# A change to a kernel

A Trainium2 kernel in raw Bass. Each change is traced through the code before it is run; then its result is given, and at the end why.

## The inputs

From the reference program:

~~~python
D_MODEL = 1024
BATCH = 1
SEQ = 512
DEPTH = 2
HEAD_DIM = 64
ATTN_Q_HEADS = D_MODEL // (2 * HEAD_DIM)
ATTN_KV_HEADS = max(1, ATTN_Q_HEADS // 4)
RET_HEADS = D_MODEL // (2 * HEAD_DIM)
ATTN_WIDTH = ATTN_Q_HEADS * HEAD_DIM
KV_WIDTH = ATTN_KV_HEADS * HEAD_DIM
RET_WIDTH = RET_HEADS * HEAD_DIM
MIX_WIDTH = ATTN_WIDTH + RET_WIDTH
IN_SPLITS = (ATTN_WIDTH,
             ATTN_WIDTH + KV_WIDTH,
             ATTN_WIDTH + 2 * KV_WIDTH,
             ATTN_WIDTH + 2 * KV_WIDTH + RET_WIDTH,
             ATTN_WIDTH + 2 * KV_WIDTH + 2 * RET_WIDTH,
             ATTN_WIDTH + 2 * KV_WIDTH + 3 * RET_WIDTH)
IN_WIDTH = ATTN_WIDTH + 2 * KV_WIDTH + 4 * RET_WIDTH
WINDOW = 128
ATTN_BLOCK = 128
RET_CHUNK = 128
ROPE_THETA = 10000.0
RET_THETA = 10000.0
D_FF = ((8 * D_MODEL // 3 + 127) // 128) * 128
LN_EPS = 1e-5
GN_EPS = 1e-6
DEEPNORM_ALPHA = (2 * DEPTH) ** 0.25
DEEPNORM_BETA = (8 * DEPTH) ** -0.25
DEPTH_2 = 1
N_META = 16
A_HEADS = 4
A_DK = 64
def setup_inputs(seed=0):
    out = dict(first_inputs(seed))
    for name, value in second_inputs(seed + 1).items():
        if name != "x":
            out[name + "_2"] = value
    return out
def setup_inputs(seed=0):
    import zlib
    import numpy as np
    out = dict(_drawn_inputs(seed))
    spreads = {}
    factors = {'attn_sinks': 8.0,
     'ffn1_norm_2': 4.47,
     'a_q_norm_2': 5.986,
     'a_k_norm_2': 6.563,
     'a_subln_2': 7.926,
     'b_kv_norm_2': 8.0,
     'b_q_norm_2': 8.0,
     'ffn2_norm_2': 8.0}
    for name, (base, spread) in spreads.items():
        noise = np.random.default_rng([zlib.crc32(name.encode()), seed]).standard_normal(out[name].shape)
        drawn = base * np.exp(spread * noise) if base else spread * noise
        out[name] = __import__('jax').numpy.asarray(drawn.astype(out[name].dtype))
    for name, factor in factors.items():
        out[name] = (out[name] * factor).astype(out[name].dtype)
    return out
~~~

## The kernel

This version passes the check below. Parts that the changes do not touch are left out, as marked.

~~~python
from contextlib import ExitStack
import numpy as np
import concourse.bass as bass
from concourse import mybir
F32 = mybir.dt.float32
F32R = mybir.dt.float32r
ALU = mybir.AluOpType
ACT = mybir.ActivationFunctionType
AX = mybir.AxisListType
P = 128
BIG = 1.0e30
SEQ = 512
META = 16
LEN = META + SEQ
# ... lines 15 to 17 left out
HALF = LEN // 2
D = 1024
KT = D // P
DEPTH = 2
D_FF = 2816
FT = D_FF // P
# ... lines 24 to 51 left out
    def at(self, key):
        return self.sem, self.value[key]
    def inc(self, key):
        assert self.keys[self.told] == key, (self.keys[self.told], key)
        self.told += 1
        return self.sem, self.by
# ... lines 58 to 60 left out
    def inc(self):
        self.count += 1
        return self.sem, 1
    def done(self):
        return self.sem, self.count
# ... lines 66 to 68 left out
    def wait_ge(self, sem, value):
        if self.seen.get(id(sem), 0) < value:
            self.seen[id(sem)] = value
            self.eng.wait_ge(sem, value)
def pieces(matrix, col_tile, tiles, first=0):
# ... lines 74 to 78 left out
        at = min(range(count + 1 - n), key=lambda a: (max(age[a:a + n]), a))
# ... lines 80 to 83 left out
def weight_plan():
    plan, first = [], {}
    def ffn(name, gate, up, down):
        first[name] = len(plan)
# ... lines 88 to 93 left out
        first[name] = len(plan)
# ... lines 95 to 118 left out
def build(nc, t):
    ctx = ExitStack()
    with ctx:
        sb = lambda name, shape, dt=F32: ctx.enter_context(nc.sbuf_tensor(name, shape, dt))
# ... lines 123 to 125 left out
        def signal(name, keys, by=1):
            keys = list(keys)
            if name not in sems:
                sems[name] = [ctx.enter_context(nc.semaphore(name)), 0]
            sem, base = sems[name]
            sems[name][1] += by * len(keys)
            return Signal(sem, base, keys, by)
        act_own = Own(ctx.enter_context(nc.semaphore("act_own")))
        dve_own = Own(ctx.enter_context(nc.semaphore("dve_own")))
        pool_own = Own(ctx.enter_context(nc.semaphore("pool_own")))
        x = sb("x", [P, KT, LEN])
        x_hi = sb("x_hi", [P, KT, LEN], F32R)
        x_lo = sb("x_lo", [P, KT, LEN], F32R)
# ... lines 139 to 141 left out
        hid = [sb(f"hid{i}", [P, LEN]) for i in range(2)]
        z_sum = sb("z_sum", [P, LEN])
# ... lines 144 to 157 left out
        def gain(name, k=0, n=1):
            return gains[:, gain_at[name] + k:gain_at[name] + k + n]
# ... lines 160 to 167 left out
        w_used = signal("w_used", everything)
# ... lines 169 to 171 left out
        def act_split(until):
            while turn["act"] <= min(until, len(plan) - 1):
                u = turn["act"]
                turn["act"] += 1
                n, r, s = plan[u][3] * P, u % RAW_SLOTS, u % SPLIT_SLOTS
                act.wait_ge(*loaded[r].at(u))
                if u >= SPLIT_SLOTS:
                    act.wait_ge(*w_used.at(u - SPLIT_SLOTS))
                nc.scalar.copy(w_hi[s][:, 0:n], w_raw[r][:, 0:n]).then_inc(*w_high.inc(u))
        def dve_split(until):
            while turn["dve"] <= min(until, len(plan) - 1):
# ... lines 183 to 188 left out
                nc.vector.tensor_tensor(
                    w_lo[s][:, 0:n], w_raw[r][:, 0:n], w_hi[s][:, 0:n].bitcast(F32),
                    ALU.subtract).then_inc(*w_low_dve.inc(u))
        def pool_split(until):
            while turn["pool"] <= min(until, len(plan) - 1):
# ... lines 194 to 199 left out
                nc.gpsimd.tensor_tensor(
                    w_lo[s][:, 0:n], w_raw[r][:, 0:n], w_hi[s][:, 0:n].bitcast(F32),
                    ALU.subtract).then_inc(*w_low_pool.inc(u))
# ... lines 203 to 216 left out
        def pe_piece(u, outs, operand, first, final, ks=None):
# ... lines 218 to 234 left out
        def outs_of(bank, wide, cut=None, part=None):
            if wide:
                both = [(psum[:, bank, 0:HALF], slice(0, HALF)),
                        (psum[:, bank + 1, 0:HALF], slice(HALF, LEN))]
                return both if part is None else [both[part]]
            a, b = ((META, LEN), (META, cut), (cut, LEN))[0 if part is None else part + 1]
            return [(psum[:, bank, a - META:b - META], slice(a, b))]
        def x_operand(entry, part):
            last = entry.parts[-1] if part is None else part
            def operand(k):
                return x_hi[:, k, :], x_lo[:, k, :], entry.hi(k, last), entry.lo(k, last)
            return operand
        def pe_group(u0, wide, banks, entry, tiles=GROUP):
            entry.pe_begin()
            for part in entry.parts if len(entry.parts) > 1 else [None]:
                for k in range(KT):
                    for i in range(tiles):
                        outs = outs_of(banks[i], wide, entry.cut, part)
# ... lines 253 to 260 stand in the diff
            bank = lambda i: (i % gap) * width
            cols = slice(0, LEN) if wide else TOK
# ... lines 263 to 268 stand in the diff
            h_low = signal("h_low", range(FT))
            last_bank = (bank(n_up + KT - 1), 1 if wide else 5)
            view = halves if wide else (lambda tile: tile)
            product = two_halves if wide else (lambda b: psum[:, b, :])
            def held(i):
# ... lines 274 to 279 stand in the diff
            def hidden(k):
                return h_hi[:, k, :], h_lo[:, k, :], h_high.at(k), h_low.at(k)
            def ffn_pe():
                for i in range(group):
                    pe_wait_banks(held(i))
                pe_group(u0, wide, [bank(i) for i in range(group)], entry, group)
                for i in range(group, n_up):
# ... lines 287 to 289 left out
                    pe_piece(u0 + i, outs_of(bank(i), wide), x_operand(entry, None),
                             True, True).then_inc(*w_used.inc(u0 + i))
                for m in range(KT - 1):
                    pe_wait_banks(held(n_up + m))
                    for p in range(3):
                        u = u_down + 3 * m + p
                        pe_piece(u, outs_of(bank(n_up + m), wide), hidden, p == 0,
                                 p == 2).then_inc(*w_used.inc(u))
                        leave.pe_after(m, p)
                u = u_down + 3 * (KT - 1)
                pe_wait_banks(held(n_up + KT - 1))
                outs = outs_of(last_bank[0], wide, leave.cut, 0)
# ... lines 302 to 306 left out
                outs = outs_of(last_bank[1] - (1 if wide else 0), wide, leave.cut, 1)
# ... lines 308 to 310 left out
                done.then_inc(*w_used.inc(u))
                pe_piece(u + 1, outs, hidden, False, False).then_inc(*w_used.inc(u + 1))
                pe_piece(u + 2, outs, hidden, False, True).then_inc(*w_used.inc(u + 2))
            def ffn_act():
                for s in range(n_up + 3 * KT - 2):
                    act_split(u0 + s + AHEAD)
                    if prepare and s == 15:
                        prepare.act()
# ... lines 319 to 325 stand in the diff
                        nc.scalar.activation(view(hid[f % 2][:, cols]), product(bank(2 * f)),
                                             ACT.Silu).then_inc(*silu.inc(f))
                    if 2 <= s <= n_up and s % 2 == 0:
                        act.wait_ge(*gated.at(f - 1))
                        nc.scalar.copy(h_hi[:, f - 1, cols],
                                       hid[(f - 1) % 2][:, cols]).then_inc(*h_high.inc(f - 1))
                    if s > n_up:
                        leave.act_after(*divmod(s - n_up, 3))
            def ffn_dve():
                for s in range(n_up + 3 * KT - 2):
                    f = s // 2
                    if s > n_up and (s - n_up) % 3 == 0:
                        leave.dve_before((s - n_up) // 3, bank)
                    dve_split(u0 + s + AHEAD)
                    if prepare and s in (11, 16):
                        prepare.dve((s - 11) // 5)
                    if 2 <= s <= n_up and s % 2 == 0:
# ... lines 343 to 350 stand in the diff
                        nc.vector.tensor_tensor(
# ... lines 352 to 357 stand in the diff
            leave.last_bank = last_bank
            leave.u_down = u_down
            leave.n_up, leave.bank = n_up, bank
            ffn_pe()
            ffn_act()
            ffn_dve()
            if prepare:
                prepare.pool()
            pool_split(u0 + n_up + 3 * KT - 1)
            sp_load(u0 + n_up + 3 * KT - 1)
            for i in range(n_up + KT - gap, n_up + KT - 1):
                for b in range(width):
                    left[bank(i) + b] = [leave.z.at(i - n_up)]
# ... lines 371 to 374 left out
        class Norm:
            def __init__(self, tag, wide, u_next, ends=True, splits=True):
                self.tag, self.wide, self.u_next = tag, wide, u_next
                self.cut = HALF if wide else MID
                self.parts = (0, 1)
                begin = 0 if wide else META
                self.cols = (slice(begin, self.cut), slice(self.cut, LEN))
                self.all = slice(begin, LEN)
                both = [(k, p) for p in (0, 1) for k in range(KT)]
                if ends:
                    last = [(KT - 1, 0), (KT - 1, 1)]
                    self.half_down = signal("half_down", [0])
                    self.z = signal("z", [*range(KT - 1), *last])
                    self.sq = signal("sq", [*range(KT - 1), *last])
                    self.sq_total = signal("sq_total", range(1, KT - 1))
                self.summed = signal("summed", (0, 1))
                self.root = signal("root", (0, 1))
                self.inverse = signal("inverse", (0, 1))
                self.scaled = signal("scaled", both)
                if splits:
                    self.high = signal("x_high", both)
# ... lines 396 to 403 stand in the diff
                return self.low.at((k, part))
            def pe_sum(self, at, tile, part, start, stop):
                return nc.tensor.matmul(
                    psum[:, 6 + part, at:at + self.n(part)], ones[:], tile[:, self.cols[part]],
                    start=start, stop=stop, skip_group_check=True)
            def last_done(self, part):
                return self.half_down.at(0) if part == 0 else w_used.at(self.u_last)
            def last_product(self, part):
                return outs_of(self.last_bank[part] - (part if self.wide else 0), self.wide,
                               self.cut, part)[0][0]
# ... lines 414 to 423 left out
            def act_square_last(self, part):
                act.wait_ge(*self.z.at((KT - 1, part)))
                act.wait_ge(*self.sq_total.at(KT - 3))
                c = self.cols[part]
                nc.scalar.activation(square[1][:, c], x[:, KT - 1, c],
                                     ACT.Square).then_inc(*self.sq.inc((KT - 1, part)))
# ... lines 430 to 437 left out
            def dve_low(self, k, part, value, made):
                c = self.cols[part]
                dve.wait_ge(*self.high.at((k, part)))
                if made is not None:
                    dve.wait_ge(*made)
                nc.vector.tensor_tensor(x_lo[:, k, c], value, x_hi[:, k, c].bitcast(F32),
                                        ALU.subtract).then_inc(*self.low.inc((k, part)))
# ... lines 445 to 449 left out
        class LayerNorm(Norm):
            def __init__(self, tag, scale, g, b, eps_col, u_next, splits=True):
                Norm.__init__(self, tag, False, u_next, True, splits)
                self.scale, self.g, self.b, self.eps_col = scale, g, b, eps_col
                both = [(k, p) for p in (0, 1) for k in range(KT)]
# ... lines 455 to 462 left out
            def act_part(self, part):
                c, n = self.cols[part], self.n(part)
                act.wait_ge(*self.summed.at(part))
                nc.scalar.activation(neg_mean[:, c], psum[:, 6 + part, 0:n], ACT.Square,
                                     scale=1.0 / D).then_inc(*self.mean2.inc(part))
                act.wait_ge(*self.variance.at(part))
                nc.scalar.activation(
                    z_sum[:, c], z_sum[:, c], ACT.Sqrt,
                    bias=eps[:, self.eps_col:self.eps_col + 1]).then_inc(*self.root.inc(part))
            def act_out(self, k, part):
                c = self.cols[part]
                act.wait_ge(*self.scaled.at((k, part)))
                nc.scalar.activation(x_hi[:, k, c], x[:, k, c], ACT.Identity,
                                     bias=gain(self.b, k)).then_inc(*self.high.inc((k, part)))
                nc.scalar.activation(x[:, k, c], x[:, k, c], ACT.Identity,
                                     bias=gain(self.b, k)).then_inc(*self.moved.inc((k, part)))
            def finish_act(self):
                self.act_square_last(0)
                self.act_part(0)
                act_split(self.u_next + 2)
                for k in range(KT // 2):
                    if k == 2:
                        self.act_square_last(1)
                    self.act_out(k, 0)
                self.act_part(1)
                for k in range(KT // 2, KT):
                    self.act_out(k, 0)
                act_split(self.u_next + 3)
                for k in range(KT):
                    self.act_out(k, 1)
            def dve_part(self, part):
                c, n = self.cols[part], self.n(part)
                dve.wait_ge(*self.mean2.at(part))
                nc.vector.scalar_tensor_tensor(
                    z_sum[:, c], psum[:, 6 + part, 256:256 + n], 1.0 / D, neg_mean[:, c],
                    ALU.mult, ALU.subtract).then_inc(*self.variance.inc(part))
                dve.wait_ge(*self.root.at(part))
                nc.vector.reciprocal(z_sum[:, c], z_sum[:, c]).then_inc(*self.inverse.inc(part))
            def dve_centre(self, k, part):
                c, n = self.cols[part], self.n(part)
                dve.wait_ge(*self.inverse.at(part))
                nc.vector.scalar_tensor_tensor(
                    x[:, k, c], psum[:, 6 + part, 0:n], -1.0 / D, x[:, k, c],
                    ALU.mult, ALU.add).then_inc(*self.centred.inc((k, part)))
            def dve_scale(self, k, part):
                c = self.cols[part]
                dve.wait_ge(*self.centred.at((k, part)))
                nc.vector.scalar_tensor_tensor(
                    x[:, k, c], x[:, k, c], gain(self.g, k), z_sum[:, c],
                    ALU.mult, ALU.mult).then_inc(*self.scaled.inc((k, part)))
            def dve_lowered(self, k, part):
                self.dve_low(k, part, x[:, k, self.cols[part]], self.moved.at((k, part)))
            def dve_z_last(self, part):
                c = self.cols[part]
                dve.wait_ge(*self.last_done(part))
                nc.vector.tensor_tensor(x[:, KT - 1, c], x[:, KT - 1, c],
                                        self.last_product(part),
                                        ALU.add).then_inc(*self.z.inc((KT - 1, part)))
            def finish_dve(self):
                order = [(k, p) for p in (0, 1) for k in range(KT)]
                self.dve_z_last(0)
                self.dve_part(0)
                self.dve_centre(0, 0)
                for i, (k, part) in enumerate(order):
                    if (k, part) == (2, 0):
                        self.dve_z_last(1)
                    if (k, part) == (4, 0):
                        self.dve_part(1)
                    if i + 1 < len(order):
                        self.dve_centre(*order[i + 1])
                    self.dve_scale(k, part)
                    if i:
                        self.dve_lowered(*order[i - 1])
                self.dve_lowered(*order[-1])
# ... lines 537 to 540 left out
            def pe_late(self, part):
                pe.wait_ge(*self.z.at((KT - 1, part)))
                self.pe_sum(0, x[:, KT - 1, :], part, False, True)
                pe.wait_ge(*self.sq.at((KT - 1, part)))
                self.pe_sum(256, square[1], part, False,
                            True).then_inc(*self.summed.inc(part))
# ... lines 547 to 550 left out
        class FfnNorm(LayerNorm):
# ... lines 552 to 584 left out
            def dve_before(self, m, bank):
                k = m - 1
                dve.wait_ge(*w_used.at(self.u_down + 3 * k + 2))
                product = psum[:, bank(self.n_up + k), :]
                if k < EARLY:
                    dve.wait_ge(*self.x_before(k))
                    nc.vector.scalar_tensor_tensor(
                        x[:, k, TOK], x[:, k, TOK], self.scale, product,
                        ALU.mult, ALU.add).then_inc(*self.z.inc(k))
# ... lines 594 to 597 left out
            def dve_after(self, m, p):
                if (m, p) == (EARLY, 1):
                    dve.wait_ge(*self.negated.at(0))
                    for k in range(EARLY, KT):
                        dve.wait_ge(*self.x_before(k))
                        nc.vector.scalar_tensor_tensor(
                            x[:, k, TOK], x[:, k, TOK], self.scale, neg_mean[:, TOK],
                            ALU.mult, ALU.add).then_inc(*self.shifted.inc(k))
# ... lines 606 to 619 left out
        class RmsNorm(Norm):
# ... lines 621 to 626 left out
            def product(self, bank):
                return two_halves(bank) if self.wide else psum[:, bank, :]
            def view(self, tile):
                return halves(tile) if self.wide else tile
# ... lines 631 to 642 left out
            def pe_late(self, part):
                pe.wait_ge(*self.sq.at((KT - 1, part)))
                self.pe_sum(0, square[1], part, False, True).then_inc(*self.summed.inc(part))
# ... lines 646 to 648 left out
            def dve_z(self, m, product, done):
                dve.wait_ge(*done)
                dve.wait_ge(*self.x_before(m))
                view = self.view(x[:, m, self.all])
# ... lines 653 to 659 left out
            def dve_z_last(self, part):
                c = self.cols[part]
                dve.wait_ge(*self.last_done(part))
                dve.wait_ge(*self.x_before(KT - 1))
                nc.vector.scalar_tensor_tensor(
                    x[:, KT - 1, c], self.last_product(part), self.scale, x[:, KT - 1, c],
                    ALU.mult, ALU.add).then_inc(*self.z.inc((KT - 1, part)))
            def act_root(self, part):
                act.wait_ge(*self.summed.at(part))
                nc.scalar.activation(
                    z_sum[:, self.cols[part]], psum[:, 6 + part, 0:self.n(part)], ACT.Sqrt,
                    bias=eps[:, 1:2], scale=1.0 / D).then_inc(*self.root.inc(part))
            def act_out(self, k, part):
                c = self.cols[part]
                act.wait_ge(*self.scaled.at((k, part)))
                nc.scalar.copy(x_hi[:, k, c], self.y[k % 4][:, c]).then_inc(
                    *self.high.inc((k, part)))
            def finish_act(self):
                self.act_square_last(0)
                self.act_root(0)
                act_split(self.u_next + 2)
                for k in range(KT):
                    if k == 2:
                        self.act_square_last(1)
                    if k == 4:
                        self.act_root(1)
                    self.act_out(k, 0)
                act_split(self.u_next + 3)
                for k in range(KT):
                    self.act_out(k, 1)
            def dve_inverse(self, part):
                c = self.cols[part]
                dve.wait_ge(*self.root.at(part))
                nc.vector.reciprocal(z_sum[:, c], z_sum[:, c]).then_inc(*self.inverse.inc(part))
            def dve_scale(self, k, part):
                c = self.cols[part]
                dve.wait_ge(*self.inverse.at(part))
                nc.vector.scalar_tensor_tensor(
                    self.y[k % 4][:, c], x[:, k, c], gain(self.g, k), z_sum[:, c],
                    ALU.mult, ALU.mult).then_inc(*self.scaled.inc((k, part)))
            def dve_lowered(self, k, part):
                self.dve_low(k, part, self.y[k % 4][:, self.cols[part]], None)
            def finish_dve(self):
                order = [(k, p) for p in (0, 1) for k in range(KT)]
                self.dve_z_last(0)
                self.dve_inverse(0)
                for i, (k, part) in enumerate(order):
                    if (k, part) == (2, 0):
                        self.dve_z_last(1)
                    if (k, part) == (5, 0):
                        self.dve_inverse(1)
                    self.dve_scale(k, part)
                    if i:
                        self.dve_lowered(*order[i - 1])
                self.dve_lowered(*order[-1])
            def finish_pool(self):
                self.pool_squares()
                pool_split(self.u_next + 3)
# ... lines 718 to 729 stand in the diff
                both = [(k, p) for p in (0, 1) for k in range(KT)]
                self.second = SecondNorm(tag + "_rms", True, g2, u_next, ends=False)
                self.second.first = self
                self.sq2 = signal("sq2", both)
                self.total2 = signal("total2", [key for key in both if key[0]])
            def spread(self, part):
                return slice(0, MID) if part == 0 else slice(MID, LEN)
            def act_out(self, k, part):
                c, full = self.cols[part], self.spread(part)
                act.wait_ge(*self.scaled.at((k, part)))
# ... lines 740 to 795 stand in the diff
                pool_split(self.u_next + 2)
                for part in (0, 1):
                    full = self.spread(part)
                    for k in range(1, KT):
                        pool.wait_ge(*self.sq2.at((k, part)))
                        if k > 1:
                            pool.wait_ge(*self.total2.at((k - 1, part)))
                        nc.gpsimd.tensor_tensor(
                            sq_sum[:, full], sq_sum[:, full], square[k % 2][:, full],
                            ALU.add).then_inc(*self.total2.inc((k, part)))
                pool_split(self.u_next + 3)
            def pe_rms(self, part):
                pe.wait_ge(*self.centred.at((KT - 1, part)))
                pe.wait_ge(*self.total2.at((KT - 1, part)))
                self.second.pe_sum(0, sq_sum, part, True, True).then_inc(
                    *self.second.summed.inc(part))
            def leave_banks(self):
                left[4] = [self.negated.at(0)]
                for part in (0, 1):
                    left[6 + part] = [self.second.root.at(part)]
        class Output(RmsNorm):
            def __init__(self, x_done):
                RmsNorm.__init__(self, "out", False, None, None, x_done, 0.5)
# ... lines 819 to 836 left out
        class MixNorm(LayerNorm):
# ... lines 838 to 845 left out
            def dve_first(self, m, product):
                dve.wait_ge(*w_used.at(self.u_out + m))
                dve.wait_ge(*self.x_before(m))
                nc.vector.scalar_tensor_tensor(
                    x[:, m, TOK], x[:, m, TOK], self.scale, product,
                    ALU.mult, ALU.add).then_inc(*self.z_first.inc(m))
# ... lines 852 to 869 left out
            def dve_second(self, m, product):
                dve.wait_ge(*w_used.at(self.u_out + KT + m))
# ... lines 872 to 894 left out
        def mixer_1(layer, entry, leave):
# ... lines 896 to 935 left out
                        order += [(tile + q / 4, "product", (tile, q)) for q in range(4)]
# ... lines 937 to 1290 left out
            def mixer_dve():
                dve.wait_ge(*tab_loaded.at(0))
                for step, item in order:
# ... lines 1294 to 1375 left out
                    elif step == "state":
# ... lines 1377 to 1382 left out
                        for n in range(1, NB - 1):
                            dve.wait_ge(*stated.at((item, n - 1)))
                            nc.vector.scalar_tensor_tensor(
# ... lines 1386 to 1388 left out
                                ALU.mult, ALU.add).then_inc(*stated.inc((item, n)))
                    elif step == "o_centred":
                        dve.wait_ge(*o_summed.at(item))
                        nc.vector.scalar_tensor_tensor(
                            o[item % 2], psum[:, banks["r_sum", item][0], :], -1.0 / HD,
                            o[item % 2], ALU.mult, ALU.add).then_inc(*o_centred.inc(item))
# ... lines 1395 to 1397 left out
                    elif step == "r_low":
                        dve.wait_ge(*r_high.at(item))
                        nc.vector.tensor_tensor(
                            x_lo[:, 4 + item, TOK], y_r[:, item, :],
                            x_hi[:, 4 + item, TOK].bitcast(F32),
                            ALU.subtract).then_inc(*r_low.inc(item))
# ... lines 1404 to 1407 left out
            def mixer_pool():
                pool.wait_ge(*w_used.at(u0 - 1))
# ... lines 1410 to 1414 left out
                for step, item in order:
                    if step == "split":
                        pool_split(item)
                    elif step == "sine":
# ... lines 1419 to 1421 left out
                        nc.gpsimd.tensor_tensor(swap[item % 2], swap[item % 2], sin,
                                                ALU.mult).then_inc(*sine.inc(item))
                    elif step == "prob":
# ... lines 1425 to 1427 left out
                        nc.gpsimd.tensor_tensor(
                            s, s, small[item % 2][:, 8:12].unsqueeze(2).to_broadcast(
                                [P, 4, width]), ALU.mult).then_inc(*prob_made.inc(item))
                    elif step == "weighted":
# ... lines 1432 to 1435 left out
                        nc.gpsimd.tensor_tensor(
                            q_w[item % 2][:].rearrange("p (n c) -> p n c", n=NB),
                            q_r[item % 2][:].rearrange("p (n c) -> p n c", n=NB),
                            table("w_q")[:, item * P:(item + 1) * P].unsqueeze(1).to_broadcast(
                                [P, NB, P]), ALU.mult).then_inc(*weighted.inc(item))
                    elif step == "o_norm":
                        pool.wait_ge(*o_inverse.at(item))
                        nc.gpsimd.tensor_tensor(y_r[:, item, :], o[item % 2], o_sq[:],
                                                ALU.mult).then_inc(*o_normed.inc(item))
                    elif step == "r_gated":
                        pool.wait_ge(*gate_made.at(item))
                        pool.wait_ge(*o_normed.at(item))
                        nc.gpsimd.tensor_tensor(y_r[:, item, :], y_r[:, item, :], raw[item % 2],
                                                ALU.mult).then_inc(*r_gated.inc(item))
# ... lines 1450 to 1468 left out
            def out_pe():
                for m in range(KT - 1):
                    pe.wait_ge(*tile_reader(IN_TILES_1 + KT + m - GROUP))
                    pe_piece(u_second + m, outs_of(bank(m), False), y_operand, True,
                             True).then_inc(*w_used.inc(u_second + m))
# ... lines 1474 to 1482 left out
                pe_piece(u, outs, y_operand, False, True, [2, 3]).then_inc(*w_used.inc(u))
# ... lines 1484 to 1520 left out
        class Prepare:
# ... lines 1522 to 1525 left out
            def pool(self):
                nc.gpsimd.dma_start(self.hot, t["distance_hot"]).then_inc(*hot_loaded.inc(0))
                nc.gpsimd.dma_start(self.table, t["rel_bias"]).then_inc(*bias_loaded.inc(0))
                nc.gpsimd.dma_start(self.cut, t["distance_mask"]).then_inc(*cut_loaded.inc(0))
# ... lines 1530 to 1548 left out
            def dve(self, step):
                if step == 0:
                    g0 = gain_at["lambda_q1"]
                    nc.vector.tensor_tensor(
                        lam[0:HD, 2:4], gains[0:HD, g0:g0 + 3:2], gains[0:HD, g0 + 1:g0 + 4:2],
                        ALU.mult).then_inc(*lam_steps.inc(0))
# ... lines 1555 to 1558 left out
                    nc.vector.tensor_scalar(
                        self.rows, psum[0:8, 6, 0:REL_N], lam[0:8, 0:1], None,
                        ALU.subtract).then_inc(*bias_rows.inc(1))
                    dve.wait_ge(*bias_rows.at(1))
                    dve.wait_ge(*cut_loaded.at(0))
                    nc.vector.tensor_tensor(self.rows, self.rows, self.cut, ALU.add).then_inc(
                        *bias_rows.inc(2))
                else:
                    dve.wait_ge(*lam_exped.at(0))
                    nc.vector.tensor_tensor(lam[:, 6:7], lam[:, 5:6], lam[:, 4:5],
                                            ALU.subtract).then_inc(*lam_steps.inc(1))
# ... lines 1570 to 1576 stand in the diff
                self.z_first = signal("z_first", range(KT))
                self.x_before = self.z_first.at
            def dve_first(self, m, product):
                dve.wait_ge(*w_used.at(self.u_out + m))
                dve.wait_ge(*self.first_before(m))
                nc.vector.tensor_tensor(x[:, m, TOK], x[:, m, TOK], product, ALU.add).then_inc(
                    *self.z_first.inc(m))
        def mixer_2(entry, leave):
# ... lines 1585 to 1657 left out
                        order += [(tile + q / 4, "product", (tile, q)) for q in range(4)]
# ... lines 1659 to 2207 left out
            def mixer_dve():
                dve.wait_ge(*edge_loaded.at(0))
                for step, item in order:
# ... lines 2211 to 2261 left out
                    elif step == "rounds":
# ... lines 2263 to 2271 left out
                        for i in range(per_chunk):
# ... lines 2273 to 2278 left out
                            if i < per_chunk - 1:
                                last.then_inc(*dve_own.inc())
                        last.then_inc(*tell(step, item))
                    elif step == "keep":
                        n = keys(item)
                        dve.wait_ge(*made("rounds", (item, chunks - 1)))
                        nc.vector.tensor_scalar(
                            keep[:, keep_at[item]:keep_at[item + 1]], rank[:, 0:n], -2.0 * BIG,
                            -BIG, ALU.not_equal, ALU.mult).then_inc(*tell(step, item))
                    elif step == "a_bias":
# ... lines 2289 to 2297 left out
                        for m in range(2):
                            s, r = a_s[item % 2][m], q_root[h][:, 2 * b + m:2 * b + m + 1]
                            view = two_views(at, m, n)
                            nc.vector.scalar_tensor_tensor(
                                s[:, w0:n], view[:, w0:n], r,
                                window[:, h, WINDOW_2 - (n - w0):], ALU.mult,
                                ALU.add).then_inc(*dve_own.inc())
                            if w0:
                                nc.vector.tensor_scalar(
                                    s[:, 0:w0], view[:, 0:w0], r, None,
                                    ALU.mult).then_inc(*dve_own.inc())
                        dve.wait_ge(*dve_own.done())
                        for m in range(2):
                            nc.vector.tensor_reduce(st[:, m:m + 1], a_s[item % 2][m][:, 0:n],
                                                    AX.X, ALU.max).then_inc(*dve_own.inc())
                        dve.wait_ge(*dve_own.done())
                        nc.vector.tensor_scalar(st[:, 0:2], st[:, 0:2], -1.0, None,
                                                ALU.mult).then_inc(*tell(step, item))
                    elif step == "a_mix":
# ... lines 2317 to 2319 left out
                        nc.vector.reciprocal(st[:, 4:6], st[:, 2:4]).then_inc(*dve_own.inc())
                        dve.wait_ge(*dve_own.done())
                        nc.vector.scalar_tensor_tensor(
                            st[:, 6:7], st[:, 5:6], lam[:, 6:7], st[:, 2:3], ALU.mult,
                            ALU.mult).then_inc(*dve_own.inc())
                        dve.wait_ge(*dve_own.done())
# ... lines 2326 to 2328 left out
                    elif step == "o_norm":
                        dve.wait_ge(*made("o_root", item))
                        nc.vector.reciprocal(o_root[item], o_root[item]).then_inc(*dve_own.inc())
                        dve.wait_ge(*dve_own.done())
                        y = q_a[item][:].rearrange("p (n d) -> p n d", n=NB)
                        nc.vector.scalar_tensor_tensor(
                            y, y, 1.0 - LAM_INIT,
                            o_root[item].unsqueeze(2).to_broadcast([P, NB, P]), ALU.mult,
                            ALU.mult).then_inc(*tell(step, item))
                    elif step == "a_y_low":
                        dve.wait_ge(*made("a_y_high", item))
                        nc.vector.scalar_tensor_tensor(
                            x_lo[:, item, TOK], psum[:, bank("a_y_turn", item), :],
                            gain("a_subln"), x_hi[:, item, TOK].bitcast(F32), ALU.mult,
                            ALU.subtract).then_inc(*tell(step, item))
                    elif step == "b_mask":
# ... lines 2345 to 2351 left out
                        view = two_banks(at, n) if n > 512 else psum[:, at, 0:n]
# ... lines 2353 to 2356 left out
                    elif step == "b_top":
# ... lines 2358 to 2363 left out
                        dve.wait_ge(*dve_own.done())
                        nc.vector.tensor_scalar(st[:, 0:1], st[:, 0:1], -1.0, None,
                                                ALU.mult).then_inc(*tell(step, item))
# ... lines 2367 to 2370 left out
                    elif step == "b_y_low":
                        dve.wait_ge(*made("b_y_high", item))
                        nc.vector.tensor_tensor(
                            x_lo[:, 4 + item, TOK], psum[:, bank("b_y_turn", item), :],
                            x_hi[:, 4 + item, TOK].bitcast(F32), ALU.subtract).then_inc(
# ... lines 2376 to 2378 left out
            def mixer_pool():
                pool.wait_ge(*w_used.at(u0 - 1))
# ... lines 2381 to 2418 left out
            def out_pe():
# ... lines 2420 to 2432 left out
                pe_piece(u, outs, y_operand, False, True, [2, 3]).then_inc(*w_used.inc(u))
# ... lines 2434 to 2462 left out
        x_loaded = [signal(f"x_loaded{k}", [k], by=16) for k in range(KT)]
        meta_loaded = signal("meta_loaded", [0], by=16)
        ident_loaded = signal("ident_loaded", [0], by=16)
        half_loaded = signal("half_loaded", [0], by=16)
        gains_loaded = signal("gains_loaded", [0], by=16)
        ones_set = signal("ones_set", [0])
        eps_set = signal("eps_set", range(8))
# ... lines 2470 to 2477 stand in the diff
            def hi(self, k, part):
                return start_high.at(k)
            def lo(self, k, part):
                return start_low.at(k)
        def start_sp():
            sp_load(0)
# ... lines 2484 to 2494 left out
        def start_act():
            act_split(0)
            for k in range(KT):
                act.wait_ge(*x_loaded[k].at(k))
                nc.scalar.copy(x_hi[:, k, TOK], x[:, k, TOK]).then_inc(*start_high.inc(k))
            act_split(2)
        def start_dve():
# ... lines 2502 to 2512 left out
            for k in range(KT):
                dve.wait_ge(*start_high.at(k))
                nc.vector.tensor_tensor(
                    x_lo[:, k, TOK], x[:, k, TOK], x_hi[:, k, TOK].bitcast(F32),
                    ALU.subtract).then_inc(*start_low.inc(k))
# ... lines 2518 to 2529 left out
        entry = Start()
        for layer in range(DEPTH):
# ... lines 2532 to 2535 left out
            entry = norm
# ... lines 2537 to 2540 left out
            entry = norm
# ... lines 2542 to 2548 left out
            entry = norm
# ... lines 2550 to 2552 left out
        entry = norm
# ... lines 2554 to 2566 left out
    order = [h for j in range(HEADS // 2) for h in (j, HEADS // 2 + j)]
    shape = w.shape
    w = w.reshape(shape[:axis] + (HEADS, HD) + shape[axis + 1:])
    return np.take(w, order, axis=axis).reshape(shape)
def rotary_tables():
# ... lines 2572 to 2577 left out
    parts = []
# ... lines 2579 to 2582 left out
def shape_tables():
# ... lines 2584 to 2594 left out
    parts = {
# ... lines 2596 to 2602 left out
    at, cols, n = {}, [], 0
    for name, v in parts.items():
        at[name] = (n, n + v.shape[1])
# ... lines 2606 to 2662 left out
    gain_at, cols = {}, []
# ... lines 2664 to 2699 left out
~~~

## The check

Each version is built for the chip and then run in the instruction-level simulator with its race detector on. The run must end, and the outputs must be finite and agree with the reference within bounds. A version can fail by a data race, a semaphore race, a deadlock, NaN or inf, wrong values, a read of memory that it has not written, or a refusal by the build. The simulator fills memory that was never written with NaN and refuses most reads of bytes that still belong to an earlier tile.

## Change 1, to the kernel above

~~~diff
--- before.py
+++ after.py
@@ -253,8 +253,7 @@
                         done = pe_piece(u0 + i, outs, x_operand(entry, part), True, True, [k])
                         if k == KT - 1 and part in (None, 1):
                             done.then_inc(*w_used.inc(u0 + i))
-                    if part == 0 and k == 1:
-                        entry.pe_late(1)
+                    entry.pe_within(part, k)
         def ffn(tag, u0, wide, entry, leave, group=GROUP, prepare=None):
             n_up, gap, width = 2 * FT, 3 if wide else 4, 2 if wide else 1
             u_down = u0 + n_up
@@ -263,6 +262,8 @@
             own = ExitStack()
             h_hi = own.enter_context(nc.sbuf_tensor("h_hi_" + tag, [P, FT, LEN], F32R))
             h_lo = own.enter_context(nc.sbuf_tensor("h_lo_" + tag, [P, FT, LEN], F32R))
+            if entry.late:
+                rooted = signal("ffn_rooted", range(FT))
             silu = signal("ffn_silu", range(FT))
             gated = signal("ffn_gated", range(FT))
             h_high = signal("h_high", range(FT))
@@ -274,6 +275,8 @@
                 if i < gap:
                     return [w for b in range(width) for w in left[bank(i) + b]]
                 i -= gap
+                if i < n_up and entry.late:
+                    return [gated.at(i // 2) if i % 2 else rooted.at(i // 2)]
                 if i < n_up:
                     return [gated.at(i // 2) if i % 2 else silu.at(i // 2)]
                 return [leave.z.at(i - n_up)]
@@ -319,7 +322,11 @@
                     if prepare and s == 30:
                         prepare.act_stored()
                     f = s // 2
-                    if s < n_up and s % 2:
+                    if s < n_up and s % 2 and entry.late:
+                        act.wait_ge(*rooted.at(f))
+                        nc.scalar.activation(hid[f % 2][:, cols], hid[f % 2][:, cols],
+                                             ACT.Silu).then_inc(*silu.inc(f))
+                    elif s < n_up and s % 2:
                         act.wait_ge(*w_used.at(u0 + 2 * f))
                         if f >= 2:
                             act.wait_ge(*h_low.at(f - 2))
@@ -343,8 +350,13 @@
                         dve.wait_ge(*silu.at(f - 1))
                         dve.wait_ge(*w_used.at(u0 + 2 * f - 1))
                         h = view(hid[(f - 1) % 2][:, cols])
-                        nc.vector.tensor_tensor(h, h, product(bank(2 * f - 1)),
-                                                ALU.mult).then_inc(*gated.inc(f - 1))
+                        made = nc.vector.tensor_tensor(h, h, product(bank(2 * f - 1)), ALU.mult)
+                        if entry.late:
+                            made.then_inc(*dve_own.inc())
+                            dve.wait_ge(*dve_own.done())
+                            h = hid[(f - 1) % 2][:, cols]
+                            made = nc.vector.tensor_tensor(h, h, z_sum[:, cols], ALU.mult)
+                        made.then_inc(*gated.inc(f - 1))
                     if 3 <= s <= n_up + 1 and s % 2:
                         f = (s - 3) // 2
                         dve.wait_ge(*h_high.at(f))
@@ -352,6 +364,15 @@
                             h_lo[:, f, cols], hid[f % 2][:, cols],
                             h_hi[:, f, cols].bitcast(F32),
                             ALU.subtract).then_inc(*h_low.inc(f))
+                    if entry.late and s < n_up and s % 2:
+                        f = s // 2
+                        dve.wait_ge(*w_used.at(u0 + 2 * f))
+                        dve.wait_ge(*entry.inverse.at(1))
+                        if f >= 2:
+                            dve.wait_ge(*h_low.at(f - 2))
+                        nc.vector.tensor_tensor(
+                            view(hid[f % 2][:, cols]), product(bank(2 * f)),
+                            view(z_sum[:, cols]), ALU.mult).then_inc(*rooted.inc(f))
                     if s > n_up:
                         leave.dve_after(*divmod(s - n_up, 3))
             leave.u_last = u_down + 3 * KT - 1
@@ -396,8 +417,12 @@
                     self.low = signal("x_low", both)
             def n(self, part):
                 return self.cols[part].stop - self.cols[part].start
+            late = False
             def pe_begin(self):
                 pass
+            def pe_within(self, part, k):
+                if (part, k) == (0, 1):
+                    self.pe_late(1)
             def hi(self, k, part):
                 return self.high.at((k, part))
             def lo(self, k, part):
@@ -718,12 +743,48 @@
             def leave_banks(self):
                 for part in (0, 1):
                     left[6 + part] = [self.root.at(part)]
-        class SecondNorm(RmsNorm):
-            def pe_begin(self):
-                self.first.pe_late(1)
-                self.first.pe_rms(0)
-            def pe_late(self, part):
-                self.first.pe_rms(part)
+        class LateRoot(RmsNorm):
+            late = True
+            def act_out(self, k, part):
+                c = self.cols[part]
+                act.wait_ge(*(self.z.at(k) if k < KT - 1 else self.z.at((k, part))))
+                act.wait_ge(*self.z.at((KT - 1, part)))
+                nc.scalar.mul(x_hi[:, k, c], x[:, k, c], gain(self.g, k)).then_inc(
+                    *self.high.inc((k, part)))
+            def dve_lowered(self, k, part):
+                c = self.cols[part]
+                dve.wait_ge(*self.high.at((k, part)))
+                nc.vector.scalar_tensor_tensor(
+                    x_lo[:, k, c], x[:, k, c], gain(self.g, k), x_hi[:, k, c].bitcast(F32),
+                    ALU.mult, ALU.subtract).then_inc(*self.low.inc((k, part)))
+            def finish_act(self):
+                self.act_square_last(0)
+                act_split(self.u_next + 2)
+                for k in range(KT):
+                    if k == 2:
+                        self.act_square_last(1)
+                    self.act_out(k, 0)
+                act_split(self.u_next + 3)
+                for k in range(KT):
+                    self.act_out(k, 1)
+                self.act_root(0)
+                self.act_root(1)
+            def finish_dve(self):
+                self.dve_z_last(0)
+                self.dve_z_last(1)
+                for part in (0, 1):
+                    for k in range(KT):
+                        self.dve_lowered(k, part)
+                self.dve_inverse(0)
+                self.dve_inverse(1)
+        class SecondNorm(LateRoot):
+            def pe_within(self, part, k):
+                if (part, k) == (0, 1):
+                    self.first.pe_late(1)
+                if (part, k) == (1, 6):
+                    self.first.pe_rms(0)
+                if (part, k) == (1, 7):
+                    self.first.pe_rms(1)
         class BlockNorm(FfnNorm):
             def __init__(self, tag, g, b, g2, u_next, x_done):
                 FfnNorm.__init__(self, tag, g, b, u_next, x_done, False)
@@ -740,56 +801,40 @@
                 nc.scalar.activation(x[:, k, c], x[:, k, c], ACT.Identity,
                                      bias=gain(self.b, k)).then_inc(*self.moved.inc((k, part)))
                 act.wait_ge(*self.moved.at((k, part)))
+                nc.scalar.mul(x_hi[:, k, full], x[:, k, full], gain(self.second.g, k)).then_inc(
+                    *self.second.high.inc((k, part)))
                 if k >= 3:
                     act.wait_ge(*self.total2.at((k - 2, part)))
                 nc.scalar.activation((square[k % 2] if k else sq_sum)[:, full], x[:, k, full],
                                      ACT.Square).then_inc(*self.sq2.inc((k, part)))
+            def dve_lowered(self, k, part):
+                full, second = self.spread(part), self.second
+                dve.wait_ge(*second.high.at((k, part)))
+                nc.vector.scalar_tensor_tensor(
+                    x_lo[:, k, full], x[:, k, full], gain(second.g, k),
+                    x_hi[:, k, full].bitcast(F32), ALU.mult, ALU.subtract).then_inc(
+                        *second.low.inc((k, part)))
             def finish_act(self):
                 self.act_square_last(0)
                 self.act_part(0)
                 act_split(self.u_next + 2)
                 act.wait_ge(*meta_loaded.at(0))
-                for k in range(KT):
+                for k in range(KT // 2):
                     if k == 2:
                         self.act_square_last(1)
-                    if k == 4:
-                        self.act_part(1)
                     self.act_out(k, 0)
-                for k in range(KT // 2):
+                self.act_part(1)
+                for k in range(KT // 2, KT):
+                    self.act_out(k, 0)
+                act_split(self.u_next + 3)
+                for k in range(KT):
                     self.act_out(k, 1)
                 self.second.act_root(0)
-                for k in range(KT // 2, KT):
-                    self.act_out(k, 1)
-                for k in range(KT):
-                    if k == 3:
-                        self.second.act_root(1)
-                    self.second.act_out(k, 0)
-                act_split(self.u_next + 3)
-                for k in range(KT):
-                    self.second.act_out(k, 1)
+                self.second.act_root(1)
             def finish_dve(self):
-                order = [(k, p) for p in (0, 1) for k in range(KT)]
-                self.dve_z_last(0)
-                self.dve_part(0)
-                self.dve_centre(0, 0)
-                for i, (k, part) in enumerate(order):
-                    if (k, part) == (2, 0):
-                        self.dve_z_last(1)
-                    if (k, part) == (4, 0):
-                        self.dve_part(1)
-                    if (k, part) == (5, 1):
-                        self.second.dve_inverse(0)
-                    if i + 1 < len(order):
-                        self.dve_centre(*order[i + 1])
-                    self.dve_scale(k, part)
-                for i, (k, part) in enumerate(order):
-                    if (k, part) == (5, 0):
-                        self.second.dve_inverse(1)
-                    dve.wait_ge(*self.moved.at((k, part)))
-                    self.second.dve_scale(k, part)
-                    if i:
-                        self.second.dve_lowered(*order[i - 1])
-                self.second.dve_lowered(*order[-1])
+                LayerNorm.finish_dve(self)
+                self.second.dve_inverse(0)
+                self.second.dve_inverse(1)
             def finish_pool(self):
                 self.pool_sums()
                 self.pool_squares()
@@ -1570,7 +1615,7 @@
                     dve.wait_ge(*lam_steps.at(1))
                     nc.vector.tensor_scalar(lam[:, 6:7], lam[:, 6:7], LAM_INIT, None,
                                             ALU.subtract).then_inc(*lam_steps.inc(2))
-        class Mix2Norm(RmsNorm):
+        class Mix2Norm(LateRoot):
             def __init__(self, tag, g, u_next, u_out, x_done):
                 RmsNorm.__init__(self, tag, False, g, u_next)
                 self.u_out, self.u_last, self.first_before = u_out, u_out + 2 * KT - 1, x_done
@@ -2470,8 +2515,10 @@
         start_high = signal("start_high", range(KT))
         start_low = signal("start_low", range(KT))
         class Start:
-            parts, cut = (0,), None
+            parts, cut, late = (0,), None, False
             def pe_begin(self):
+                pass
+            def pe_within(self, part, k):
                 pass
             def x_done(self, m):
                 return start_low.at(m)
~~~

### Trace

1. The hunks in order.
 - `pe_group`: the fixed `pe_late(1)` call becomes `entry.pe_within(part, k)`.
 - `ffn` setup: new signal `ffn_rooted` over FT = 22 keys when `entry.late`.
 - `held`: even up pieces wait on `rooted` instead of `silu`.
 - `ffn_act`: the late Silu runs in place on `hid[f % 2]`.
 - `ffn_dve`: a second multiply by `z_sum` before `gated`, and a new `rooted` multiply from PSUM `bank(2 * f)`.
 - `Norm`: `late = False` and a default `pe_within`.
 - `LateRoot`, `SecondNorm`: `x_hi` and `x_lo` are made from `x` times gain with no root; the sums in banks 6 and 7 move to (1, 6) and (1, 7).
 - `BlockNorm`: `act_out` writes `x_hi`, `dve_lowered` writes `x_lo`, and the finish order changes.
 - `Mix2Norm` now derives from `LateRoot`; `Start` gets `late` and `pe_within`.

2. `pe_within`. The default tests `(part, k) == (0, 1)` and calls `pe_late(1)`, exactly the old condition. In `pe_group` a single-part entry passes part None, and `Start` has an empty `pe_within`, so it issues nothing. Closed.

3. Is the late arithmetic right? The gate is silu(r·g) and the up product needs r too. `rooted` gives product × `z_sum`, Silu follows, then `h * product`, then `h * z_sum`. That is silu(r·g)·(r·u). Widths: the wide case uses `view(z_sum[:, cols])` beside `view(hid...)`, and the narrow case uses TOK, 512 columns. The values agree.

4. The `hid` slots. `rooted(f)` overwrites `hid[f % 2]`, whose former content f-2 is read by the scalar copy and by the `h_low` subtract. At f = 2 (s = 5) the vector queue waits `h_low.at(0)`, issued at s = 3 after `h_high.at(0)`. At f = 21 (s = 43) it waits `h_low.at(19)`, issued at s = 41. Silu waits `rooted.at(f)`. The second `gated` multiply reads what the first wrote, behind `dve.wait_ge(*dve_own.done())`. This satisfies the Trainium skill's page on VectorE, under which the DRAIN does not make a same-engine read-after-write safe. Closed.

5. The PSUM banks of the up pieces. Wide has gap 3: piece 3 waits `held(3)`, index 0, `rooted.at(0)`; piece 4 waits `gated.at(0)`; the last, piece 43, has index 40, `rooted.at(20)`. `rooted(20)` is issued at s = 41 and needs only piece 40, which is older. No cycle. `gated` is incremented after the first multiply has read PSUM, in queue order. Both operations take one PSUM input. Closed.

6. Can `z_sum` be overwritten while the FFN still reads it? The leaving `RmsNorm` writes it in `act_root`, after `summed`, after the last square, after `z` from the vector queue, which follows every `gated`. Closed for that writer; other lines of the norms are left out.

7. `LateRoot.act_out` overwrites `x_hi` part by part. For `Mix2Norm`, `x_hi` still holds the out-projection operand. The write waits `self.z.at((KT - 1, part))`. For part 0 that follows `half_down`, after which the remaining output is for part 1 columns only. For part 1 it follows `w_used.at(self.u_last)`. The order is present through the tensor products' own signals. `x_lo` follows `high`. Closed.

8. `BlockNorm`. `x_hi[:, k, full]` with part 0 spans 0 to MID, covering the wide norm's 0 to HALF, and part 1's low edge is covered by key (k, 0), which the PE has passed. The meta columns are covered by `act.wait_ge(*meta_loaded.at(0))` before the first `act_out`, and DVE gets that transitively through `second.high`. `moved` is waited on before the new multiply.
 The PE at (0, 1) needs `low((1, 0))`. The vector queue issues it at i = 2, after `dve_z_last(1)` and before `dve_part(1)` at i = 4. Scalar reaches `act_square_last(1)` at k = 2, then `act_part(1)` after k = 3. So `pe_late(1)` can run. `pe_rms(0)` at (1, 6) waits `total2((7, 0))` and `pe_rms(1)` at (1, 7) waits `total2((7, 1))`; Pool and scalar reach both without needing the PE's root sum. Root and inverse come last on both queues. No local cycle.
 `act_root(0)` overwrites `z_sum`, which `dve_scale` reads; scalar has by then waited `scaled((7, 1))` of the first norm. Closed.

9. Each removed increment must be matched with the counts reserved for it. Old `SecondNorm` and `Mix2Norm` ran `dve_scale`, which ends in `.then_inc(*self.scaled.inc((k, part)))`, 16 times per norm. `LateRoot.finish_dve` calls only `dve_z_last`, `dve_lowered` and `dve_inverse`; `BlockNorm.finish_dve` now calls `LayerNorm.finish_dve`, which scales only with the first norm's `self.scaled`. Thus `second.scaled` gets no increment at all. Does anything wait on it? `LateRoot.act_out` does not, so inside that norm nothing stalls.

10. Is the semaphore private to that norm? `Norm.__init__` has the unconditional line `self.scaled = signal("scaled", both)`, a name without `tag`. `signal` looks up `sems[name]`, takes `sem, base = sems[name]`, then executes `sems[name][1] += by * len(keys)`. The semaphore is shared, and each norm reserves 16 counts whether they are delivered or not. `splits` and `ends` exist as conditions around `x_high`, `x_low`, `z` and `sq`; `scaled` sits outside both, and the diff does not alter it.
 Numbers: let B be the base for `BlockNorm`'s own norm. It holds B+1 to B+16 and delivers all 16. `second`, built with `ends=False`, reserves B+17 to B+32 and delivers none. The next norm built, the one leaving the wide FFN, has base B+32, so key (0, 0) is B+33.

11. Run that next norm. It is a splitting `RmsNorm` that feeds the second mixer. Vector: `dve_z_last(0)`, `dve_inverse(0)`, `dve_scale(0, 0)`: semaphore B+17. Then `dve_scale(1, 0)`: B+18, and `dve_lowered(0, 0)` waits `self.high.at((0, 0))`. Scalar: `act_out(0, 0)` first executes `act.wait_ge(*self.scaled.at((0, 0)))`, a wait for B+33. `x_high` comes only after it. Scalar waits for 15 more scale increments, vector waits for scalar's `high`, and the PE waits for `entry.hi`. None can move. Does a cached value let the wait through? The `wait_ge` wrapper skips only when `seen` already holds the value, and nothing has waited that high. Does a reset close the gap? None stands in the printed lines. The body of `Signal` is left out, but `at` returns `self.value[key]` and `base` is passed in, so the reserved counts enter the value.

12. Could the norm after the wide FFN be of another class? Its construction is in left-out lines. `mixer_2` takes an `entry`, and neither late class can stand there, since the mixer has no late scaling in the diff. An ordinary `RmsNorm.act_out` therefore waits on `scaled`. `root`, `inverse`, `summed`, `x_high` and `x_low` are still fully incremented, so `scaled` is the only shortfall.

13. Weighing. The slot reuse, bank release, column spreads and late scaling hold together. The certain fault is the shared count: 16 reserved and never delivered by `SecondNorm`, met by the next ordinary norm on every schedule before any output is stored. `Mix2Norm` too reserves 16 and never delivers them. The forecast is a hang with scalar, vector and tensor queues blocked.

Verdict before the run: it deadlocks (chance of passing: 4 in 100).

### Result

The version deadlocked.

~~~text
DeadlockException: Deadlock detected!
simulate(): machine quiescent with 28 timeline(s) still parked — deadlock:
  core 0 I-21128: parked on SemWait { wait: SyncWait { sync_type: semaphore, id: 142, ant_name: Some("scaled"), wait_mode: sem_ge_imm, wait_value: Some(113), wait_reg: None }, receive_overhead_ns: 8 }
  core 0 I-21175: parked on SemWait { wait: SyncWait { sync_type: semaphore, id: 143, ant_name: Some("x_high"), wait_mode: sem_ge_imm, wait_value: Some(97), wait_reg: None }, receive_overhead_ns: 7 }
[cut]
~~~

## Trying a fix

Steps 10 and 11 found this: scalar is parked on `scaled` at 113, which fits B = 80 and B+33, and `x_high` waits for 97 behind it. A repair must stop reserving 16 counts for each late norm; `Norm.__init__` covers both `SecondNorm` and `Mix2Norm`.

~~~diff
--- before.py
+++ after.py
@@ -412,5 +412,6 @@
                 self.root = signal("root", (0, 1))
                 self.inverse = signal("inverse", (0, 1))
-                self.scaled = signal("scaled", both)
+                if not self.late:
+                    self.scaled = signal("scaled", both)
                 if splits:
                     self.high = signal("x_high", both)
~~~

The late norms now reserve no counts on `scaled`, so the norm after the wide FFN waits for 97, which its own first scale delivers. The class attribute `late` is readable in the constructor. The risks are a left-out line that reads `scaled` of a late norm, and a fault in the second mixer or the narrow late FFN, which the failed run had not reached. Their printed waits look complete, so passing is likely. Chance of passing: 85 in 100.

The patched version passed the check.

The pass confirms that the reservation in `Norm.__init__` was the fault, and that no other check of the simulator fails in the second mixer or the narrow late FFN; the patched version was not run on a chip. The patch cures the fault: a late norm reserves nothing on `scaled`, and no wait is added. It gives up no overlap and no part of the change. The sentence that a repair must stop reserving the counts is too strong: delivering the 16 reserved increments of each late norm before the next norm's increments would also restore the count. No further place to mend shows in the printed lines.

## Why change 1 failed

The deciding rule comes from the code: on a semaphore shared by name, every key that `signal` reserves must be incremented if a later user of that semaphore is to pass its waits, because each later base counts it. Before the change `SecondNorm` and `Mix2Norm` kept the rule through `RmsNorm.dve_scale`, which delivered all 16 keys of each. A chip would hang too, because the missing increments are absent from the program.

The trace in hindsight. Steps 9 to 11 decided the case, and step 11's stop 15 short also holds.

Step 5 is false in "needs only piece 40": `rooted(20)` also waits for `h_low.at(18)` and `entry.inverse.at(1)`. Its conclusion of no cycle stands. Step 1's "even up pieces wait on `rooted`" holds only for gap 4; with the wide gap of 3 the waiting pieces are odd ones, such as piece 3 in step 5.

Step 12 rested on left-out construction lines. The reported counts support its result without naming the class. The value B = 80 also rests on those lines: 113 shows that 112 counts were reserved before, and the split into 80 and 32 follows only if the parked norm is the one built right after `SecondNorm`. Step 7 leaned partly on the unprinted out-projection of `mixer_2`.

`Mix2Norm`'s own 16 undelivered counts, named in step 13, were never reached by the failing run. The patched version covers that class with the same condition. Its pass also settles, for the simulator only, the doubts about `hid` reuse, banks and `z_sum`.

To carry over. When a subclass stops calling the method that delivers a signal's increments, check whether the base class still reserves those counts on a semaphore shared by name, and compute the next user's first wait value.
